# A change to a kernel

A Trainium2 kernel in raw Bass. Each change is traced through the code before it is run; then its result is given, and at the end why.

## The inputs

From the reference program:

~~~python
D_MODEL = 1024
BATCH = 1
SEQ = 1024
DEPTH = 1
PLE_DIM = 256
EPS = 1e-6
GLA_HEADS = 4
GLA_DK = 64
GLA_DV = 128
GLA_RANK = 16
GLA_TAU = 16.0
GLA_CHUNK = 64
GLA_WIDTH = GLA_HEADS * GLA_DV
NSA_HEADS = 8
NSA_KV_HEADS = 2
NSA_GROUP = NSA_HEADS // NSA_KV_HEADS
NSA_DH = 64
NSA_WIDTH = NSA_HEADS * NSA_DH
NSA_KVW = NSA_KV_HEADS * NSA_DH
CMP_LEN = 32
CMP_STRIDE = 16
CMP_HIDDEN = 2 * NSA_DH
SLC_BLOCK = 64
SLC_TOPN = 16
WINDOW = 512
Q_BLOCK = 128
N_BRANCH = 3
ROPE_THETA = 500000.0
ROPE_DIM = NSA_DH // 4
MIX_WIDTH = GLA_WIDTH + NSA_WIDTH
SPLIT_SIZES = [
    GLA_HEADS * GLA_DK,
    GLA_HEADS * GLA_DK,
    GLA_WIDTH,
    GLA_RANK,
    GLA_WIDTH,
    NSA_WIDTH,
    NSA_KVW, NSA_KVW,
    NSA_KVW, NSA_KVW,
    NSA_KVW, NSA_KVW,
    NSA_HEADS * N_BRANCH,
    NSA_WIDTH,
]
IN_WIDTH = int(sum(SPLIT_SIZES))
SPLIT_POINTS = [int(v) for v in np.cumsum(SPLIT_SIZES)[:-1]]
kernel_name = "hymba_gla_nsa_sandwich_ple"
_drawn_inputs = setup_inputs
def setup_inputs(seed: int = 0) -> dict:
    key = jax.random.key(seed)
    ks = jax.random.split(key, 24)
    f32 = jnp.float32
    def nrm(k, shape, scale):
        return jax.random.normal(k, shape, f32) * scale
    def gain(k, shape):
        return 1.0 + 0.01 * jax.random.normal(k, shape, f32)
    L = DEPTH
    return {
        "x": nrm(ks[0], (BATCH, SEQ, D_MODEL), 1.0),
        "p": nrm(ks[1], (DEPTH, BATCH, SEQ, PLE_DIM), 1.0),
        "pre_norm": gain(ks[2], (L, D_MODEL)),
        "w_in": nrm(ks[3], (L, D_MODEL, IN_WIDTH), D_MODEL ** -0.5),
        "gla_a_up": nrm(ks[4], (L, GLA_RANK, GLA_HEADS * GLA_DK), GLA_RANK ** -0.5),
        "gla_a_bias": nrm(ks[5], (L, GLA_HEADS * GLA_DK), 0.1),
        "gla_out_norm": gain(ks[6], (L, GLA_DV)),
        "cmp_pos_k": nrm(ks[7], (L, CMP_LEN, NSA_DH), 0.02),
        "cmp_w1_k": nrm(ks[8], (L, CMP_LEN * NSA_DH, CMP_HIDDEN), (CMP_LEN * NSA_DH) ** -0.5),
        "cmp_w2_k": nrm(ks[9], (L, CMP_HIDDEN, NSA_DH), CMP_HIDDEN ** -0.5),
        "cmp_pos_v": nrm(ks[10], (L, CMP_LEN, NSA_DH), 0.02),
        "cmp_w1_v": nrm(ks[11], (L, CMP_LEN * NSA_DH, CMP_HIDDEN), (CMP_LEN * NSA_DH) ** -0.5),
        "cmp_w2_v": nrm(ks[12], (L, CMP_HIDDEN, NSA_DH), CMP_HIDDEN ** -0.5),
        "w_out": nrm(ks[13], (L, MIX_WIDTH, D_MODEL), MIX_WIDTH ** -0.5),
        "post_norm": gain(ks[14], (L, D_MODEL)),
        "ple_proj": nrm(ks[15], (L, PLE_DIM, D_MODEL), PLE_DIM ** -0.5),
        "ple_gate": nrm(ks[16], (L, D_MODEL, D_MODEL), D_MODEL ** -0.5),
        "ple_norm": gain(ks[17], (L, D_MODEL)),
    }
def setup_inputs(seed=0):
    import zlib
    import numpy as np
    out = dict(_drawn_inputs(seed))
    spreads = {}
    factors = {'pre_norm': 4.432,
     'gla_out_norm': 46.924,
     'cmp_pos_k': 90.107,
     'cmp_pos_v': 157.159,
     'post_norm': 124.55,
     'ple_norm': 200.0,
     'gla_a_bias': 2.776}
    for name, (base, spread) in spreads.items():
        noise = np.random.default_rng([zlib.crc32(name.encode()), seed]).standard_normal(out[name].shape)
        drawn = base * np.exp(spread * noise) if base else spread * noise
        out[name] = __import__('jax').numpy.asarray(drawn.astype(out[name].dtype))
    for name, factor in factors.items():
        out[name] = (out[name] * factor).astype(out[name].dtype)
    return out
~~~

## The kernel

This version passes the check below. Parts that the changes do not touch are left out, as marked.

~~~python
from contextlib import ExitStack
import numpy as np
import concourse.bass as bass
from concourse import mybir
F32 = mybir.dt.float32
F32R = mybir.dt.float32r
BF16 = mybir.dt.bfloat16
U16 = mybir.dt.uint16
U32 = mybir.dt.uint32
ALU = mybir.AluOpType
ACT = mybir.ActivationFunctionType
FREE = mybir.AxisListType.X
P = 128
SEQ, DM = 1024, 1024
NT = SEQ // P
KD = DM // P
EPS = 1e-6
GH, GDK, GDV, RANK = 4, 64, 128, 16
# ... lines 19 to 32 left out
RROWS = 112
# ... lines 34 to 79 left out
def build_program(nc, a):
    chunks = chunk_plan()
    cidx = {c[0]: i for i, c in enumerate(chunks)}
    piece0 = [sum(c[2] for c in chunks[:i]) for i in range(len(chunks) + 1)]
    bank0 = [sum(c[3] for c in chunks[:i]) for i in range(len(chunks) + 1)]
    RAW, SPLIT = 3, 3
# ... lines 86 to 88 left out
    def region(kb):
        at = used[0]
        used[0] += int(kb * 1024)
        return at
    def sb(name, shape, dt, at):
        return nc.alloc_sbuf_tensor_at(name, shape, dt, offset=at)
# ... lines 95 to 97 left out
    R4 = region(22)
# ... lines 99 to 105 left out
    Wh = sb("w_hi", [P, SPLIT, 512], F32R, R2 + 6144)
    Wl = sb("w_lo", [P, SPLIT, 512], F32R, R2 + 12288)
# ... lines 108 to 118 left out
    AGW = sb("rank_w_lo48_hi", [P, KD, RROWS + 256], F32R, R3)
    AGL = sb("rank_w_lo256", [P, KD, 256], F32R, R3 + 11776)
# ... lines 121 to 134 left out
    def sm(name, shape, dt=F32, size=4):
# ... lines 136 to 138 left out
        at = small[0]
        small[0] += (n + 31) // 32 * 32
        assert small[0] <= R8 + int(7.9 * 1024)
        return sb(name, shape, dt, at)
# ... lines 143 to 162 left out
    HCT = sb("cmp_hT", [P, 2, 128], F32, R4)
    SC = sb("cmp_sig", [P, 2, P], F32, R4 + 1024)
    rrow = nc.dram_tensor("inv_rms_row", [1, SEQ], F32, kind="Internal").ap()
    GAU = sb("gla_a_up", [P, 256], F32, R4 + 20480)
    GGN = sb("gla_gain", [P, GDV], F32, R4 + 21504)
    GBI = sb("gla_bias", [P, 2], F32, R4 + 22016)
# ... lines 169 to 171 left out
    GB = sb("gla_b", [P, 2, SEQ], F32, R4 + 12288)
    XB = [sb(f"gla_x{i}", [P, 2, SEQ], F32, at) for i, at in enumerate((R7, R7 + 8192, R6))]
    ATT = sb("gla_att", [P, NT, GH, P], F32, R6 + 16384)
    GM = sb("gla_masks", [P, len(LEVELS), P], F32, R4 + 8192)
    DG = sb("gla_diag", [P, NT, GH], F32, R4 + 20480)
    GBL = sb("gla_decay_last", [P, 2, NT], F32, R4 + 22432)
    KTN = sb("gla_k_dec_tok", [P, NT, 256], F32, R7 + 8192)
    GS = sb("gla_state", [P, NT - 1, 2, P], F32, R4 + 12288)
# ... lines 180 to 185 left out
    PWN = sb("p_win", [P, 2, GRP, WT * P], F32, R4)
    PCM = sb("p_cmp", [P, 2, GRP, 64], F32, R4 + 20480)
# ... lines 188 to 203 left out
    GPO = sb("post_gain", [P, DM], F32, R4)
    GPL = sb("ple_gain", [P, DM], F32, R4 + 4096)
    TMP = sb("out_tmp", [P, 3, DM], F32, R4 + 8192)
    HTh = sb("hT_hi", [P, KD, SEQ], F32R, R1)
    HTl = sb("hT_lo", [P, KD, SEQ], F32R, R6)
    GATE = sb("ple_gate_e", [P, NT, DM], F32, R3)
# ... lines 210 to 215 stand in the diff
    PSUM = ctx.enter_context(nc.psum_tensor("psum", [P, 8, 512], F32))
    def bank(i):
        return PSUM[:, i, :]
    def sem(name):
        return ctx.enter_context(nc.semaphore(name))
# ... lines 221 to 248 left out
    s_wlo = sem("w_lo_made")
    s_wused = sem("w_used")
    s_bank = sem("bank_done")
# ... lines 252 to 332 left out
    s_hh = sem("h_made")
    s_htr = sem("h_turned")
    s_hhi = sem("hT_hi_made")
    s_hlo = sem("hT_lo_made")
    s_ptr = sem("p_turned")
# ... lines 338 to 343 stand in the diff
    s_tss = sem("last_sumsq")
    s_tr = sem("last_rms")
    s_to = sem("last_normed")
    s_ty = sem("last_gained")
# ... lines 348 to 351 left out
    plain = {"gv", "nq", "woA", "woB"}
    wide = {"woA", "woB", "pgA", "pgB", "ppA", "ppB"}
    def reader(c, b):
        name = chunks[c][0]
        if name in plain:
            return "A" if b % 2 == 0 else "D"
        return "A" if name in ("pgA", "pgB") else "D"
    order = [(c, b) for c in range(len(chunks)) for b in range(chunks[c][3])]
    read_count = {}
    n_read = {"A": 0, "D": 0}
    for c, b in order:
# ... lines 363 to 368 stand in the diff
        last = {reader(c, b): b for b in range(chunks[c][3])}
        for b in last.values():
            wait_read(eng, c, b)
    piece = [(c, k) for c in range(len(chunks)) for k in range(chunks[c][2])]
    def final_piece(c):
        return chunks[c][2] - (2 if chunks[c][0] in wide else 1)
    def place(c, b):
        col, t = divmod(b, 4)
        return t + 4 * (chunks[c][0][2] == "B"), slice(512 * col, 512 * col + 512)
    used_count = []
    for c, k in piece:
        used_count.append((used_count[-1] if used_count else 0) + (c > 0 and k < final_piece(c)))
    def wait_used(eng, i):
        c, k = piece[i]
        if k < final_piece(c):
            eng.wait_ge(s_wused, used_count[i])
        elif k == chunks[c][2] - 1:
            eng.wait_ge(s_bank, bank0[c + 1])
        else:
            eng.wait_ge(s_bank, bank0[c] + 4)
    def normed(t):
        return TMP[:, t]
    def w_hi(i):
        if i < KD:
# ... lines 393 to 405 stand in the diff
        return AGR[:, i] if i < KD else raw[:, i % RAW]
    def wait_loaded(eng, i):
        if i < KD:
            eng.wait_ge(s_ag[[lo <= i < hi for lo, hi in LOADS].index(True)], 48)
        else:
            eng.wait_ge(s_raw[i % RAW], 16 * ((i - KD) // RAW + 1))
    def turned_parts(u):
        lo, hi = GROUPS[min(u // 4, 2)]
        ks = [2 * (u % 4), 2 * (u % 4) + 1] if u < KD else [u - KD]
        return [(k, lo, hi, bank(3 + u % 5)[:, n * 256:n * 256 + (hi - lo) * P]) for n, k in enumerate(ks)]
# ... lines 416 to 418 left out
    def gla_out(t, h):
        at = t % 2 * 256 + h // 2 * P
        return bank(t // 2 * 2 + h % 2)[:, at:at + P]
# ... lines 422 to 431 left out
    EARLY = 2
# ... lines 433 to 443 left out
    for s, (kv, qt, br) in enumerate(steps):
# ... lines 445 to 448 left out
    for s_, (kv_, qt_, br_) in enumerate(steps):
# ... lines 450 to 460 left out
    for e_, (s_, g_) in enumerate(events):
# ... lines 462 to 468 left out
        score_freed[s_, g_] = sorted({last_in[b_] for b_ in taken_} - {None}, key=events.index)
# ... lines 470 to 488 left out
    def buffer_free(s):
        if s < 6:
            return 0
        late = EARLY <= s // 3 < EARLY + 2 and s % 3 == 1
# ... lines 493 to 498 left out
        return max(stacks.index(x) for x in need) + 1
# ... lines 500 to 502 left out
    def attention_timeline():
        ops, after = {}, {}
# ... lines 505 to 533 left out
        for u, (kind, _, half) in enumerate(stacks):
            before = [v for v in range(u) if stack_bank[v] == stack_bank[u]]
            late = 16 if u >= soon else 0
# ... lines 537 to 638 left out
        after = {op: [d for d in after[op] if d in ops] for op in ops}
# ... lines 640 to 651 left out
        def lay(backwards, rank, weight):
# ... lines 653 to 655 left out
            missing, ready = {op: len(needs[op]) for op in ops}, dict.fromkeys(ops, 0)
            end, line = {}, []
            heads = {kind: (kind, queue[kind].pop()) for kind in kinds if queue[kind]}
            while heads:
                best = None
                for kind, op in heads.items():
# ... lines 662 to 664 left out
                    at = max(free.get(eng, 0) - overlap.get(eng, 0), ready[op])
# ... lines 666 to 701 left out
    def _(sp):
# ... lines 703 to 706 left out
        def load_rank_pieces(n):
            lo, hi = LOADS[n]
            rows, w = slice(lo * P, hi * P), a["w_in"][0]
            for at, col, size in ((0, NG_, 32), (32, GA, RANK), (48, NKC, 256)):
                sp.dma_start(AGR[:, lo:hi, at:at + size],
                             w[rows, col:col + size].rearrange("(k p) c -> p k c", p=P)).then_inc(s_ag[n], 16)
        def load_piece(i):
            c, k = piece[i]
            name = chunks[c][0]
            if i >= KD + RAW:
                sp.wait_ge(s_wlo, i - RAW + 1)
# ... lines 718 to 722 left out
            if name[:2] in ("wo", "pg", "pp"):
                w = {"wo": a["w_out"], "pg": a["ple_gate"], "pp": a["ple_proj"]}[name[:2]][0]
# ... lines 725 to 728 left out
        def even_keys(pair, half):
            cols = slice(half * 512, half * 512 + 512)
            sp.wait_ge(s_qlo, stacks.index(("k", pair, half)) + 1)
# ... lines 732 to 752 left out
        sp.wait_ge(s_wlo, KD)
        for n, (w1, w2, pe) in enumerate((("cmp_w1_k", "cmp_w2_k", "cmp_pos_k"),
# ... lines 755 to 761 left out
        for i in range(KD + RAW, piece0[cidx["nzB"]] + RAW):
            load_piece(i)
            if i == piece0[cidx["gqk"]] + 6:
                sp.wait_ge(s_rt, 2)
                sp.dma_start(rrow, RT[0:1, :]).then_inc(s_rst, 16)
            if i == piece0[cidx["nzA"]] + 5:
# ... lines 768 to 770 left out
            if i == piece0[cidx["gv"]] + 4:
# ... lines 772 to 774 left out
        for kind, n in timeline:
            if kind == "load":
                load_piece(piece0[cidx["nzB"]] + n)
            elif kind == "wo_load":
                sp.wait_ge(s_qtr, len(stacks))
                load_piece(piece0[cidx["woA"]] + n)
            elif kind == "masks":
                sp.wait_ge(s_qtr, stacks.index(("q", 3, 0)) + 1)
                sp.dma_start(MK[:], a["masks"]).then_inc(s_mk, 16)
            elif kind == "even_keys":
# ... lines 785 to 794 stand in the diff
                sp.dma_start(PR[:], a["p"][0, 0].rearrange("(t p) d -> p t d", p=P)).then_inc(s_pin, 16)
            if 0 < n <= NT:
                sp.dma_start(H[:, n - 1], a["x"][0, (n - 1) * P:n * P, :]).then_inc(s_h, 16)
            elif n == NT + 1:
                sp.dma_start(GPO[:], a["post_norm"][0].partition_broadcast(P)).then_inc(s_gn, 16)
                sp.dma_start(GPL[:], a["ple_norm"][0].partition_broadcast(P)).then_inc(s_gn, 16)
        for t in (4, 5):
            sp.wait_ge(s_hh, t + 1)
# ... lines 803 to 814 left out
    def _(pe):
# ... lines 816 to 827 left out
        def project_rank(group, k):
            lo, hi = GROUPS[group]
            pe.wait_ge(s_wlo, k + 1)
# ... lines 831 to 838 left out
            if group and last:
                mm.then_inc(s_bank, 1)
            for m in (1, 2):
                wh = AGW[:, k, RROWS + P * (m - 1):RROWS + P * m]
                wl = AGL[:, k, P * (m - 1):P * m]
                pe.matmul(out(m, P), wh, xh, start=first, stop=False)
                pe.matmul(out(m, P), wh, xl, start=False, stop=False)
                mm = pe.matmul(out(m, P), wl, xh, start=False, stop=last)
                if group and last:
                    mm.then_inc(s_bank, 1)
# ... lines 849 to 875 left out
        for k in range(KD):
# ... lines 877 to 880 left out
                    pe.matmul(bank(6 + half), CT[:, C_ONE:C_ONE + 1].to_broadcast([P, P]),
                              DR[:, half].rearrange("p t j -> p (t j)"), start=True, stop=True).then_inc(s_rrow, 1)
            if k == 6:
                pe.wait_ge(s_gau, 48)
# ... lines 885 to 891 stand in the diff
            for k in range(kt):
                i = piece0[c] + k
                pe.wait_ge(s_wlo, i + 1)
                wh, wl = w_hi(i), w_lo(i)
                kk, col = divmod(k, 2) if name in wide else (k, 0)
# ... lines 897 to 902 stand in the diff
                        ready(b)
                    elif first and c > 0 and b < chunks[c - 1][3]:
                        wait_read(pe, c - 1, b)
                    if moving:
                        lo, hi = cuts[b if name in gate_bank else b // 2]
                        ts = slice(0, 512) if name in gate_bank else slice(b % 2 * 512, b % 2 * 512 + 512)
                        ops = ((wh[:, lo:hi], xh[:, ts]), (wh[:, lo:hi], xl[:, ts]), (wl[:, lo:hi], xh[:, ts]))
                        out = bank(gate_bank[name][b] if name in gate_bank else b)[0:hi - lo, :]
                    else:
                        t = place(c, b)[0] if name in wide else b
                        ts = slice(t * P, t * P + P)
                        ops = ((xh[:, ts], wh), (xh[:, ts], wl), (xl[:, ts], wh))
                        out = bank(b)
                    for n, (lhs, rhs) in enumerate(ops):
                        mm = pe.matmul(out, lhs, rhs, start=(first and n == 0), stop=(final and n == 2))
                    if final:
                        mm.then_inc(s_bank, 1)
                    if first and b in between:
                        between[b]()
                if not final:
                    mm.then_inc(s_wused, 1)
# ... lines 924 to 932 left out
        project("gqk", xt, after_ranks, begin=6)
# ... lines 934 to 937 left out
        def diagonal(t):
# ... lines 939 to 941 left out
            for ct in range(2):
                at = t * GH + 2 * ct
                mm = pe.matmul(bank(7)[:, at:at + 64], QKP[:, ct, t * P:(t + 1) * P],
# ... lines 945 to 996 left out
        def decay_level(lev, chunk):
# ... lines 998 to 1000 left out
            for half in range(2):
# ... lines 1002 to 1006 left out
                for i in range(4):
                    t = 4 * half + i
                    for ct in range(2):
                        for par in range(2):
                            r, at = slice(64 * par, 64 * par + 64), (2 * i + ct) * 64
# ... lines 1012 to 1017 left out
        def levels_read(lev):
            def ready(b):
                pe.wait_ge(s_cp, 2 * (lev - 1) + b // 2 - 1 if b >= 4 else 2 * lev + b // 2 + 1)
            return ready
        project("gv", xt, after_compression, first_order=(0, 1, 2, 3, 6, 4, 5, 7),
                between={b: diagonals(b) for b in (0, 1, 2, 3, 6)})
# ... lines 1024 to 1050 left out
        project("gz", xt, lambda b: pe.wait_ge(s_cp, 14) if b == 7 else pe.wait_ge(s_st, b + 1), begin=7)
# ... lines 1052 to 1069 left out
        project("nzA", xt, lambda b: pe.wait_ge(s_oge, gla_out_read(gate_bank["nzA"][b])))
        def gate_piece(k):
            c = cidx["nzB"]
            i = piece0[c] + k
            pe.wait_ge(s_wlo, i + 1)
            wh, wl = Wh[:, i % SPLIT], Wl[:, i % SPLIT]
            for b in range(4):
                at = gate_bank["nzB"][b]
                if k == 0 and at in gate_bank["nzA"]:
                    wait_read(pe, cidx["nzA"], gate_bank["nzA"].index(at))
                elif k == 0:
                    pe.wait_ge(s_oge, gla_out_read(at))
# ... lines 1082 to 1086 left out
        def gate_end(b):
            c = cidx["nzB"]
            out, cols = bank(gate_bank["nzB"][b]), slice(b * P, (b + 1) * P)
            for k in range(WHOLE, KD):
                i = piece0[c] + k
                if b == 0:
                    pe.wait_ge(s_wlo, i + 1)
                wh, wl = Wh[:, i % SPLIT], Wl[:, i % SPLIT]
# ... lines 1095 to 1097 left out
                if k == KD - 1:
                    mm.then_inc(s_bank, 1)
                elif b == 3:
                    mm.then_inc(s_wused, 1)
        def stack_turn(u):
# ... lines 1103 to 1106 left out
            elif half:
                wait_read(pe, cidx["nzB"], gate_bank["nzB"].index(stack_bank[u]))
            elif stack_bank[u] >= 4:
                pe.wait_ge(s_oge, gla_out_read(stack_bank[u]))
            else:
                wait_read(pe, cidx["nzA"], gate_bank["nzA"].index(stack_bank[u]))
# ... lines 1113 to 1161 left out
        def turn(u):
# ... lines 1163 to 1169 left out
            if u == 2:
                wait_read(pe, cidx["nzB"], gate_bank["nzB"].index(6))
# ... lines 1172 to 1176 left out
            else:
                for g in range(GRP):
                    at = head_column(g)
                    mm = pe.transpose(out[:, at:at + P], probs(s)[:, g, i * P:i * P + P], ident)
            mm.then_inc(s_pt, 1)
        def values(u):
# ... lines 1183 to 1189 left out
            elif first:
                wait_read(pe, cidx["nzB"], gate_bank["nzB"].index(7))
# ... lines 1192 to 1213 left out
        for kind, n in timeline:
# ... lines 1215 to 1230 left out
        def mixed(group):
            def tokens(k):
# ... lines 1233 to 1237 left out
            return tokens
# ... lines 1239 to 1243 left out
        project("woA", mixed(0), output_bank)
        pe.wait_ge(s_pin, 16)
        for u in range(4):
            wait_read(pe, cidx["woA"], 4 + u)
# ... lines 1248 to 1251 left out
        project("woB", mixed(1), lambda b: pe.wait_ge(s_pplo, b - 3) if b >= 4 else wait_read(pe, cidx["woA"], b))
        def turn_h(group):
            pe.wait_ge(s_hh, 4 * group + 4)
# ... lines 1255 to 1260 left out
        def turned_h(group):
            def tokens(k):
                pe.wait_ge(s_hlo, KD * group + k + 1)
                return HTh[:, k], HTl[:, k]
            return tokens
        def turned_p(k):
            return pTh[:, k], pTl[:, k]
        turn_h(0)
# ... lines 1269 to 1286 stand in the diff
    def _(act):
        chain = [0]
        def link(ins):
            chain[0] += 1
            ins.then_inc(s_a, 1)
            act.wait_ge(s_a, chain[0])
        act.wait_ge(s_const, 32)
        act.activation(first_table[:], CT[:, C_ONE:C_ONE + 2], ACT.Copy)
        act.wait_ge(s_gptr, 1)
        act.activation(gpre[:], bank(1)[:, 0:KD], ACT.Copy).then_inc(s_gpre, 1)
        act.wait_ge(s_gpre, 1)
        def split_hi(i):
# ... lines 1299 to 1305 stand in the diff
        def take_hi(u):
            act.wait_ge(s_xtr, u + 1)
            for k, lo, hi, ps in turned_parts(u):
                ins = act.activation(XTh[:, k, lo * P:hi * P], ps, ACT.Copy, scale=gpre[:, k:k + 1])
# ... lines 1310 to 1326 left out
        for k in range(SPLIT):
            split_hi(KD + k)
        for half in range(2):
            act.wait_ge(s_rrow, half + 1)
            act.activation(RT[:, half * 512:half * 512 + 512], bank(6 + half), ACT.Copy).then_inc(s_rt, 1)
# ... lines 1332 to 1338 stand in the diff
                    act.wait_ge(s_bank, done)
                    scale = st[:, 2, b:b + 1] if name in ("gv", "nq") else 1.0
                    if name == "gv":
                        out = GV[:, b]
                    elif name == "nq":
                        act.wait_ge(s_kdec, 1)
                        out = NQ[:, b].rearrange("p h d -> p (h d)")
                    else:
                        t, cols = place(c, b)
                        out = MIX[:, t, cols]
                    act.activation(out, ps, ACT.Copy, scale=scale).then_inc(s_eva, 1)
                elif name == "kv3":
                    act.wait_ge(s_bank, done)
                    v = ps.rearrange("p (r w c) -> p r w c", r=2, w=2)
                    act.activation(KSW[:, b].rearrange("p (r c) d -> p r (c d)", r=2), v[:, :, 0], ACT.Copy,
                                   scale=st[:, 2, b:b + 1])
                    act.activation(VS[:, b, :, :, 0:DH], v[:, :, 1].rearrange("p r (c d) -> p r c d", c=2),
                                   ACT.Copy, scale=st[:, 2, b:b + 1]).then_inc(s_vhi, 1)
                elif name == "gz":
                    act.wait_ge(s_bank, done)
                    if b >= 2:
                        wait_read(act, c, b - 2)
                    else:
                        act.wait_ge(s_cp, 2 * len(LEVELS))
                    act.activation(SG[:, b % 2], ps, ACT.Sigmoid, scale=st[:, 2, b:b + 1]).then_inc(s_sig, 1)
                elif name == "nzA":
                    gate_sigmoid(0, b)
                elif name in ("pgA", "pgB"):
                    act.wait_ge(s_bank, done)
                    t, cols = place(c, b)
                    act.activation(GATE[:, t, cols], ps, ACT.Sigmoid).then_inc(s_eva, 1)
# ... lines 1370 to 1400 left out
        def keys_to_tokens():
            act.wait_ge(s_qdec, 1)
            for w in range(4):
                act.wait_ge(s_kt, w + 1)
                act.activation(KTN[:, 2 * w:2 * w + 2].rearrange("p t c -> p (t c)"), bank(w),
                               ACT.Copy).then_inc(s_ktn, 1)
        def gla_outputs():
            for t in range(NT):
                act.wait_ge(s_o, t // 2 * 2 + 2)
                act.activation(GV[:, t].rearrange("p (c r v) -> p c r v", c=2, r=2), gla_out_tile(t),
                               ACT.Copy).then_inc(s_oge, 1)
# ... lines 1412 to 1419 left out
        def split_chunk(name, between, start=0):
# ... lines 1421 to 1430 left out
        act.activation(CB[:], bank(7)[:, 0:2], ACT.Copy).then_inc(s_cbr, 1)
# ... lines 1432 to 1459 left out
        split_hi(piece0[cidx["nzB"]])
        split_hi(piece0[cidx["nzB"]] + 1)
        read_out(cidx["nzA"])
        def stack_hi(u):
            kind, h, half = stacks[u]
            act.wait_ge(s_qtr, u + 1)
            cols, ps = slice(half * 512, half * 512 + 512), bank(stack_bank[u])
            if kind == "q":
                for par in range(2):
                    ins = act.activation(QS[0:64, 2 * h + par, cols], ps[64 * par:64 * par + 64], ACT.Copy)
            elif kind == "k":
                ins = act.activation(k_hi(2 * h + 1)[:, cols], ps, ACT.Copy)
            else:
                ins = act.activation(KC1[:, :, 0:NCMP], ps[:, 0:P].rearrange("p (c j) -> p c j", c=2)[:, :, 0:NCMP],
                                     ACT.Copy)
# ... lines 1475 to 1482 left out
        def compressed_low(s):
# ... lines 1484 to 1490 left out
            act.activation(probs(s)[:, :, 0:NCMP], low, ACT.Copy).then_inc(s_clow, 1)
# ... lines 1492 to 1495 left out
        def tile_hi(u):
# ... lines 1497 to 1501 left out
            elif u < 3:
                act.wait_ge(s_wlo, piece0[cidx["nzB"] + 1])
            else:
                act.wait_ge(s_bank, bank0[cidx["nzB"] + 1])
            act.activation(PTh[:, u % 4, 0:w], bank(4 + u % TRING)[:, 0:w], ACT.Copy).then_inc(s_phi, 1)
        def output_half(j):
# ... lines 1508 to 1510 left out
            act.activation(OB[:], bank(7)[64:128], ACT.Copy).then_inc(s_ob, 1)
        def z_hi(u):
            act.wait_ge(s_mtr, u + 1)
            act.activation(MGh[:, u % 4, u // 4 * 512:u // 4 * 512 + 512], bank(u % 4), ACT.Copy).then_inc(s_mhi, 1)
        for kind, n in timeline:
            if kind == "z_hi":
                z_hi(n)
            elif kind == "wo_hi":
                split_hi(piece0[cidx["woA"]] + n)
# ... lines 1520 to 1529 left out
            elif kind == "gate_hi":
                split_hi(piece0[cidx["nzB"]] + n)
            elif kind == "gate_sig":
                for b in range(4):
                    gate_sigmoid(1, b)
            elif kind == "stack_hi":
                stack_hi(n)
        def squares(x, t, total, done):
            act.activation(SQ[:, t % 2], x[:, t], ACT.Square, accum_out=total[:, 0, t:t + 1]).then_inc(done, 1)
# ... lines 1539 to 1545 stand in the diff
        def turn_p():
            for u in range(4):
                act.wait_ge(s_ptr, u + 1)
                act.activation(pTh[:, u // 2, u % 2 * 512:u % 2 * 512 + 512], bank(4 + u),
                               ACT.Copy).then_inc(s_pphi, 1)
# ... lines 1551 to 1554 left out
        def turn_h(group):
            for k in range(KD):
                act.wait_ge(s_htr, KD * group + k + 1)
                act.activation(HTh[:, k, 512 * group:512 * group + 512], bank(k), ACT.Copy).then_inc(s_hhi, 1)
        def gate_squares():
            for t in range(4):
                wait_read(act, cidx["ppA"], 4 + t)
                squares(GATE, t, st2, s_ess)
        def split_nsa():
            act.wait_ge(s_nend, 2 * NT)
            for m in range(4):
# ... lines 1566 to 1578 stand in the diff
                act.wait_ge(s_te, 2 * t + half + 1)
                if t >= 2:
# ... lines 1581 to 1586 stand in the diff
            pool.tensor_scalar(mean_eps, total, 1.0 / n, EPS, ALU.mult, ALU.add).then_inc(s_mean, 1)
            mean_count[0] += 1
            pool.wait_ge(s_mean, mean_count[0])
            pool.tensor_tensor(out, mean_eps, CT[:, C_HALF:C_HALF + 1].to_broadcast([P, width]),
                               ALU.pow).then_inc(done, 1)
        mean_count = [0]
        pool.wait_ge(s_const, 32)
        def x_rms(group):
            ts = slice(4 * group, 4 * group + 4)
            pool.wait_ge(s_a, sum(t < ts.stop for t in SUM_ACT))
            pool.wait_ge(s_ssq_d, sum(t < ts.stop for t in SUM_DVE))
            inverse_rms(st[:, 1, ts], st[:, 2, ts], st[:, 0, ts], DM, 4, s_rms)
        def split_lo(i):
            c, k = piece[i]
            w = chunks[c][4]
            pool.wait_ge(s_whi, i + 1)
            if i < KD:
                pool.tensor_tensor(AGW[:, i, 0:48], AGR[:, i, 0:48], AGW[:, i, RHI:RROWS].bitcast(F32), ALU.subtract)
                pool.tensor_tensor(AGL[:, i], AGR[:, i, 48:304], AGW[:, i, RROWS:].bitcast(F32),
                                   ALU.subtract).then_inc(s_wlo, 1)
                return
            pool.tensor_tensor(w_lo(i)[:, 0:w], w_in(i)[:, 0:w],
                               w_hi(i)[:, 0:w].bitcast(F32), ALU.subtract).then_inc(s_wlo, 1)
# ... lines 1610 to 1614 left out
        def gla_rms(half):
            ts = slice(4 * GH * half, 4 * GH * half + 4 * GH)
            pool.wait_ge(s_og, 4 * half + 4)
            inverse_rms(GSS[:, 1, ts], GSS[:, 2, ts], GSS[:, 0, ts], GDV, 4 * GH, s_orms)
# ... lines 1619 to 1626 left out
        for i in range(piece0[cidx["nzB"]] + 2):
# ... lines 1628 to 1631 left out
            c, k = piece[i]
            if (chunks[c][0], k) in decayed:
                decay_keys(decayed[chunks[c][0], k])
            if chunks[c][0] == "nzA" and k == 3:
# ... lines 1636 to 1647 left out
        def compressed_less_max(s):
            x = probs(s)[:, :, 0:NCMP]
            pool.wait_ge(s_csum, compressed_count(s))
            pool.tensor_tensor(x, x, NM[:, GRP * s:GRP * s + GRP].unsqueeze(2).to_broadcast([P, GRP, NCMP]),
                               ALU.subtract).then_inc(s_csub, 1)
# ... lines 1653 to 1675 left out
        for kind, n in timeline:
            if kind == "gate_lo":
                split_lo(piece0[cidx["nzB"]] + n)
            elif kind == "wo_lo":
                split_lo(piece0[cidx["woA"]] + n)
# ... lines 1681 to 1693 left out
                gated_output(n)
            elif kind == "gates":
                gates(n)
            elif kind == "cscale":
# ... lines 1698 to 1705 stand in the diff
                    pool.wait_ge(total, n)
                    ts = slice(n - 4, n)
                    inverse_rms(stats[:, 1, ts], stats[:, 2, ts], stats[:, 0, ts], DM, 4, done)
        def last_rms(t):
            ts = slice(4 + t, 5 + t)
            pool.wait_ge(s_tss, 2 * t + 2)
            pool.tensor_scalar(st2[:, 1, ts], st2[:, 0, ts], st2[:, 1, ts], EPS, ALU.add, ALU.add).then_inc(s_mean, 1)
            mean_count[0] += 1
            pool.wait_ge(s_mean, mean_count[0])
            pool.tensor_tensor(st2[:, 2, ts], st2[:, 1, ts], CT[:, C_HALF:C_HALF + 1], ALU.pow).then_inc(s_tr, 1)
# ... lines 1716 to 1726 left out
    def _(dve):
# ... lines 1728 to 1741 left out
        def take_lo(u):
            dve.wait_ge(s_xhi, u + 1)
            for k, lo, hi, ps in turned_parts(u):
                cols = slice(lo * P, hi * P)
                ins = dve.scalar_tensor_tensor(XTl[:, k, cols], ps, gpre[:, k:k + 1], XTh[:, k, cols].bitcast(F32),
                                               ALU.mult, ALU.subtract)
# ... lines 1748 to 1766 left out
        def read_out(c, banks=None):
            name = chunks[c][0]
            for b in banks or range(chunks[c][3]):
                ps, done = bank(b), bank0[c] + b + 1
                mine = reader(c, b) == "D"
                if not mine:
                    continue
                if name in plain:
                    dve.wait_ge(s_bank, done)
                    if name in ("gv", "nq"):
                        out = GV[:, b] if name == "gv" else NQ[:, b].rearrange("p h d -> p (h d)")
                        dve.tensor_scalar(out, ps, st[:, 2, b:b + 1], None, ALU.mult).then_inc(s_evd, 1)
                        continue
                    t, cols = place(c, b)
                    dve.tensor_copy(MIX[:, t, cols], ps).then_inc(s_evd, 1)
                elif name == "gqk":
                    dve.wait_ge(s_bank, done)
                    cols = slice(b % 2 * 512, b % 2 * 512 + 512)
                    dve.scalar_tensor_tensor(GQK[:, b // 2, cols], ps, GDK ** -0.5 if b < 4 else 1.0, RT[:, cols],
# ... lines 1786 to 1794 left out
                elif name == "ag":
                    half, m = divmod(b, 3)
                    cols = slice(half * 512, half * 512 + 512)
                    dve.wait_ge(s_bank, done)
# ... lines 1799 to 1814 left out
                elif name in ("ppA", "ppB"):
                    dve.wait_ge(s_bank, done)
                    t, cols = place(c, b)
                    g = GATE[:, t, cols]
                    dve.tensor_tensor(g, ps, g, ALU.mult).then_inc(s_evd, 1)
# ... lines 1820 to 1847 left out
        def level_diff(lev):
# ... lines 1849 to 1852 left out
            dve.tensor_tensor(x[:].rearrange("p c (n z) -> p (c n) z", z=z), b2,
                              b2[:, :, z // 2 - 1:z // 2].to_broadcast([P, 2 * SEQ // z, z]),
                              ALU.subtract).then_inc(s_dec_d, 1)
# ... lines 1856 to 1912 left out
        for ct in range(2):
            for t in range(NT):
                ts = slice(t * P, (t + 1) * P)
# ... lines 1916 to 1943 left out
        dve.tensor_tensor(XB[2][:].rearrange("p c (t j) -> p (c t) j", j=P),
                          b3[:, :, P - 1:P].to_broadcast([P, 2 * NT, P]), b3, ALU.subtract).then_inc(s_ddk, 1)
# ... lines 1946 to 1985 left out
        def gate_z(half, b):
            name, cols = ("nzA", "nzB")[half], slice(half * 512, half * 512 + 512)
            dve.wait_ge(s_bank, bank0[cidx[name]] + b + 1)
# ... lines 1989 to 1993 left out
        def stack_lo(u):
            kind, h, half = stacks[u]
            dve.wait_ge(s_qhi, u + 1)
            cols, ps = slice(half * 512, half * 512 + 512), bank(stack_bank[u])
# ... lines 1998 to 2052 left out
        def tile_lo(u):
# ... lines 2054 to 2056 left out
            if u < 4:
                dve.wait_ge(s_bank, bank0[cidx["nzB"] + 1])
            dve.tensor_tensor(PTl[:, u % 4, 0:w], bank(4 + u % TRING)[:, 0:w], PTh[:, u % 4, 0:w].bitcast(F32),
                              ALU.subtract).then_inc(s_plo, 1)
# ... lines 2061 to 2074 left out
        def z_lo(u):
            cols = slice(u // 4 * 512, u // 4 * 512 + 512)
            dve.wait_ge(s_mhi, u + 1)
            dve.tensor_tensor(MGl[:, u % 4, cols], bank(u % 4), MGh[:, u % 4, cols].bitcast(F32),
                              ALU.subtract).then_inc(s_mlo, 1)
        for kind, n in timeline:
# ... lines 2081 to 2096 left out
        for m in range(4):
            dve.wait_ge(s_nhi, m + 1)
            dve.tensor_tensor(MNl[:, m], NZ[:, m], MNh[:, m].bitcast(F32), ALU.subtract).then_inc(s_nlo, 1)
        def add_normed(x, t, stats, gain, done):
            link(dve.scalar_tensor_tensor(TMP[:, t % 3], x[:, t], stats[:, 2, t:t + 1], gain[:],
                                          ALU.mult, ALU.mult))
            dve.tensor_tensor(H[:, t], H[:, t], TMP[:, t % 3], ALU.add).then_inc(done, 1)
        def make_h(group):
            dve.wait_ge(s_hr, group + 1)
            for t in range(4 * group, 4 * group + 4):
                add_normed(MIX, t, st, GPO, s_hh)
        def turn_h(group):
            for k in range(KD):
                cols = slice(group * 512, group * 512 + 512)
                dve.wait_ge(s_hhi, KD * group + k + 1)
                dve.tensor_tensor(HTl[:, k, cols], bank(k), HTh[:, k, cols].bitcast(F32),
                                  ALU.subtract).then_inc(s_hlo, 1)
        read_out(cidx["woA"])
        for u in range(4):
            cols = slice(u % 2 * 512, u % 2 * 512 + 512)
            dve.wait_ge(s_pphi, u + 1)
            dve.tensor_tensor(pTl[:, u // 2, cols], bank(4 + u), pTh[:, u // 2, cols].bitcast(F32),
                              ALU.subtract).then_inc(s_pplo, 1)
# ... lines 2120 to 2122 left out
        read_out(cidx["woB"])
        turn_h(0)
        make_h(1)
        turn_h(1)
        read_out(cidx["ppA"])
        dve.wait_ge(s_er, 1)
        for t in range(4):
# ... lines 2130 to 2146 stand in the diff
                cols = slice(512 * half, 512 * half + 512)
                dve.scalar_tensor_tensor(H[:, 4 + t, cols], y[:, cols], st2[:, 2, 4 + t:5 + t], H[:, 4 + t, cols],
                                         ALU.mult, ALU.add).then_inc(s_tf, 1)
        dve.wait_ge(s_eo, 4)
        for t in range(4):
            last_e(t, 0)
# ... lines 2153 to 2159 stand in the diff
        "cmp_w2_k", "cmp_pos_v", "cmp_w1_v", "cmp_w2_v", "w_out", "post_norm", "ple_proj", "ple_gate",
        "ple_norm"]
def kernel(**inputs):
    import numpy as _np
# ... lines 2164 to 2177 left out
~~~

## The check

Each version is built for the chip and then run in the instruction-level simulator with its race detector on. The run must end, and the outputs must be finite and agree with the reference within bounds. A version can fail by a data race, a semaphore race, a deadlock, NaN or inf, wrong values, a read of memory that it has not written, or a refusal by the build. The simulator fills memory that was never written with NaN and refuses most reads of bytes that still belong to an earlier tile.

## Change 1, to the kernel above

~~~diff
--- before.py
+++ after.py
@@ -210,6 +210,8 @@
     SQ = sb("squares", [P, 2, DM], F32, R5 + 8192)
     PR = sb("p_tok", [P, NT, PLE], F32, R5)
     WX = sb("w_last", [P, 2, 2, 512], F32R, R5)
+    WXR = [sb(f"w_last_raw{j}", [P, 512], F32, at) for j, at in enumerate((R4 + 20480, R4))]
+    EX = sb("w_third_last", [P, 2, 512], F32R, R4)
     YL = sb("gained_last", [P, DM], F32, R4)
     pTh = sb("pT_ple_hi", [P, 2, SEQ], F32R, R7)
     pTl = sb("pT_ple_lo", [P, 2, SEQ], F32R, R7 + 8192)
@@ -338,6 +340,9 @@
     s_pphi = sem("p_hi_made")
     s_pplo = sem("p_lo_made")
     s_ess = sem("e_sumsq")
+    s_lastraw = sem("w_last_raw_in")
+    s_lasthi = sem("w_last_hi_made")
+    s_lastlo = sem("w_last_lo_made")
     s_er = sem("e_rms")
     s_eo = sem("out_made")
     s_te = sem("last_e_made")
@@ -363,6 +368,14 @@
         e = reader(c, b)
         n_read[e] += 1
         read_count[c, b] = n_read[e]
+    last_banks = [("g", b) for b in (0, 1, 2, 4, 5, 6)] + [("p", 4 * half + t) for t in range(3) for half in range(2)] \
+        + [("g", 3), ("g", 7), ("p", 3), ("p", 7)]
+    gate_order = [b for kind, b in last_banks if kind == "g"]
+    before_last = read_count[cidx["pgB"], 0] - 1
+    for b in gate_order:
+        read_count[cidx["pgB"], b] = before_last + gate_order.index(b) + 1
+    def last_done(kind, b):
+        return bank0[cidx["pgB"]] + last_banks.index((kind, b)) + 1
     def wait_read(eng, c, b):
         eng.wait_ge(s_eva if reader(c, b) == "A" else s_evd, read_count[c, b])
     def wait_chunk_read(eng, c):
@@ -393,13 +406,11 @@
             return AGW[:, i, RHI:]
         if 0 <= i - piece0[cidx["woA"]] < 2:
             return WEh[i - piece0[cidx["woA"]]][:]
-        late = i - (len(piece) - 2)
-        return Wh[:, i % SPLIT] if late < 0 else WX[:, late, 0]
+        return EX[:, 0] if i == len(piece) - 3 else Wh[:, i % SPLIT]
     def w_lo(i):
         if 0 <= i - piece0[cidx["woA"]] < 2:
             return WEl[i - piece0[cidx["woA"]]][:]
-        late = i - (len(piece) - 2)
-        return Wl[:, i % SPLIT] if late < 0 else WX[:, late, 1]
+        return EX[:, 1] if i == len(piece) - 3 else Wl[:, i % SPLIT]
     def w_in(i):
         if 0 <= i - piece0[cidx["woA"]] < 2:
             return WE[i - piece0[cidx["woA"]]][:]
@@ -785,10 +796,15 @@
                 even_keys(n % 2, n // 2)
             elif kind == "odd_keys":
                 odd_keys(n % 2, n // 2)
-        for i in range(piece0[cidx["woA"]] + 2, len(piece)):
+        for i in range(piece0[cidx["woA"]] + 2, len(piece) - 2):
             if i < piece0[cidx["woA"]] + 2 + RAW:
                 sp.wait_ge(s_pv, max(u for u in range(len(units)) if u % 4 == i % RAW) + 1)
             load_piece(i)
+            if i == piece0[cidx["pgB"]] + 4:
+                sp.dma_start(WXR[0][:], a["ple_proj"][0, P:2 * P, 0:512]).then_inc(s_lastraw, 16)
+            if i == piece0[cidx["pgB"]] + 6:
+                sp.wait_ge(s_hh, NT)
+                sp.dma_start(WXR[1][:], a["ple_proj"][0, P:2 * P, 512:1024]).then_inc(s_lastraw, 16)
             n = i - piece0[cidx["woA"]] - RAW
             if n == 1:
                 sp.wait_ge(s_pv, len(units))
@@ -885,7 +901,7 @@
                 for ct in range(2):
                     wait_read(pe, cidx["ag"], ct)
                     rank_up(0, ct)
-        def project(name, tokens, ready=None, begin=0, first_order=None, between={}):
+        def project(name, tokens, ready=None, begin=0, first_order=None, between={}, leave=()):
             c = cidx[name]
             _, moving, kt, banks, _ = chunks[c]
             cuts = [(m * P, (m + 1) * P) for m in range(4)]
@@ -897,6 +913,8 @@
                 first, final = kk == 0, k >= final_piece(c)
                 xh, xl = tokens(kk)
                 for b in range(4 * col, 4 * col + 4) if name in wide else range(banks):
+                    if final and b in leave:
+                        continue
                     if first:
                         b = first_order[b] if first_order else (b + begin) % banks
                     if first and ready:
@@ -1269,18 +1287,32 @@
         project("pgA", turned_h(0), lambda b: pe.wait_ge(s_hlo, b + 1))
         turn_h(1)
         project("ppA", turned_p, lambda b: pe.wait_ge(s_hlo, KD + b + 1))
-        project("pgB", turned_h(1))
+        project("pgB", turned_h(1), leave=(3, 7))
+        def last_gate_tile():
+            for half in range(2):
+                i, out = piece0[cidx["pgB"]] + 2 * (KD - 1) + half, bank(4 * half + 3)
+                ts = slice((NT - 1) * P, NT * P)
+                pe.matmul(out, HTh[:, KD - 1, ts], w_hi(i), start=False, stop=False)
+                pe.matmul(out, HTh[:, KD - 1, ts], w_lo(i), start=False, stop=False)
+                pe.matmul(out, HTl[:, KD - 1, ts], w_hi(i), start=False, stop=True).then_inc(s_bank, 1)
         c = cidx["ppB"]
         for t in range(4):
+            if t == 3:
+                last_gate_tile()
             for half, kk in ((0, 0), (0, 1), (1, 0), (1, 1)):
                 i, b = piece0[c] + 2 * kk + half, 4 * half + t
                 if kk == 0:
                     wait_read(pe, cidx["pgB"], b)
-                pe.wait_ge(s_wlo, i + 1)
+                if kk:
+                    pe.wait_ge(s_lastlo, half + 1)
+                    wh, wl = WX[:, half, 0], WX[:, half, 1]
+                else:
+                    pe.wait_ge(s_wlo, i + 1)
+                    wh, wl = w_hi(i), w_lo(i)
                 ts = slice((4 + t) * P, (5 + t) * P)
-                pe.matmul(bank(b), pTh[:, kk, ts], w_hi(i), start=(kk == 0), stop=False)
-                pe.matmul(bank(b), pTh[:, kk, ts], w_lo(i), start=False, stop=False)
-                mm = pe.matmul(bank(b), pTl[:, kk, ts], w_hi(i), start=False, stop=(kk == 1))
+                pe.matmul(bank(b), pTh[:, kk, ts], wh, start=(kk == 0), stop=False)
+                pe.matmul(bank(b), pTh[:, kk, ts], wl, start=False, stop=False)
+                mm = pe.matmul(bank(b), pTl[:, kk, ts], wh, start=False, stop=(kk == 1))
                 if kk == 1:
                     mm.then_inc(s_bank, 1)
     @block.scalar
@@ -1299,7 +1331,7 @@
             c, k = piece[i]
             w = chunks[c][4]
             wait_loaded(act, i)
-            if i >= KD + SPLIT and i < len(piece) - 2 and not 0 <= i - piece0[cidx["woA"]] < 2:
+            if i >= KD + SPLIT and i < len(piece) - 3 and not 0 <= i - piece0[cidx["woA"]] < 2:
                 own = 0 <= i - SPLIT - piece0[cidx["woA"]] < 2
                 wait_used(act, i - SPLIT - 2 * own)
             act.activation(w_hi(i)[:, 0:w], w_in(i)[:, 0:w], ACT.Copy).then_inc(s_whi, 1)
@@ -1332,7 +1364,8 @@
         def read_out(c, banks=None):
             name = chunks[c][0]
             for b in banks or range(chunks[c][3]):
-                ps, done = bank(b), bank0[c] + b + 1
+                ps = bank(b)
+                done = last_done("g", b) if name == "pgB" else bank0[c] + b + 1
                 mine = reader(c, b) == "A"
                 out = None
                 if name in plain and mine:
@@ -1539,7 +1572,7 @@
             act.wait_ge(done, t + 1)
         def output_work(name, between, start=0):
             c = cidx[name]
-            for k in range(start, chunks[c][2]):
+            for k in range(start, chunks[c][2] - 2 * (name == "ppB")):
                 split_hi(piece0[c] + k)
                 for job in between.get(k, ()):
                     job()
@@ -1566,13 +1599,16 @@
                 if m == 2:
                     wait_used(act, piece0[cidx["woA"]] + 1)
                 act.activation(MNh[:, m], NZ[:, m], ACT.Copy).then_inc(s_nhi, 1)
+        def split_last(j):
+            act.wait_ge(s_lastraw, 16 * (j + 1))
+            act.activation(WX[:, j, 0], WXR[j][:], ACT.Copy).then_inc(s_lasthi, 1)
         output_work("woA", {3: [split_nsa]}, start=2)
         output_work("woB", {1: [lambda: read_out(cidx["woA"]), turn_p], 3: [lambda: mix_squares(0)]})
         output_work("pgA", {1: [lambda: read_out(cidx["woB"]), lambda: turn_h(0)], 3: [lambda: mix_squares(1)]})
         output_work("ppA", {1: [lambda: read_out(cidx["pgA"]), lambda: turn_h(1)]})
-        output_work("pgB", {3: [gate_squares]})
-        output_work("ppB", {2: [lambda: read_out(cidx["pgB"], range(4))]})
-        read_out(cidx["pgB"], range(4, 8))
+        output_work("pgB", {3: [gate_squares], 9: [lambda: split_last(0)], 12: [lambda: split_last(1)]})
+        output_work("ppB", {})
+        read_out(cidx["pgB"], (0, 1, 2, 4, 5, 6))
         for t in range(4):
             for half in range(2):
                 cols = slice(512 * half, 512 * half + 512)
@@ -1581,6 +1617,8 @@
                     act.wait_ge(s_tss, 2 * t + half - 3)
                 act.activation(SQ[:, t % 2, cols], GATE[:, 4 + t, cols], ACT.Square, scale=DM ** -0.5,
                                accum_out=st2[:, half, 4 + t:5 + t]).then_inc(s_tss, 1)
+                if t == 2:
+                    read_out(cidx["pgB"], (3 + 4 * half,))
     @block.gpsimd
     def _(pool):
         def inverse_rms(mean_eps, out, total, n, width, done):
@@ -1698,8 +1736,13 @@
                 compressed_scale(n)
             elif kind == "scale":
                 scale_pool(n)
-        for i in range(piece0[cidx["woA"]] + 2, len(piece)):
+        for i in range(piece0[cidx["woA"]] + 2, len(piece) - 2):
             split_lo(i)
+            if i - piece0[cidx["pgB"]] in (9, 12):
+                j = (9, 12).index(i - piece0[cidx["pgB"]])
+                pool.wait_ge(s_lasthi, j + 1)
+                pool.tensor_tensor(WX[:, j, 1], WXR[j][:], WX[:, j, 0].bitcast(F32),
+                                   ALU.subtract).then_inc(s_lastlo, 1)
             for name, stats, total, n, done in (("woB", st, s_hss, 4, s_hr), ("pgA", st, s_hss, 8, s_hr),
                                                 ("pgB", st2, s_ess, 4, s_er)):
                 if i == piece0[cidx[name]] + 5:
@@ -2130,17 +2173,19 @@
             add_normed(GATE, t, st2, GPL, s_eo)
         def last_e(t, half):
             cols = slice(512 * half, 512 * half + 512)
-            dve.wait_ge(s_bank, bank0[cidx["ppB"]] + 2 * t + half + 1)
+            dve.wait_ge(s_bank, last_done("p", 4 * half + t))
             g = GATE[:, 4 + t, cols]
             dve.tensor_tensor(g, bank(4 * half + t), g, ALU.mult).then_inc(s_te, 1)
         def last_out(t):
             dve.wait_ge(s_tr, t + 1)
             dve.scalar_tensor_tensor(normed(t)[:], GATE[:, 4 + t], st2[:, 2, 4 + t:5 + t], GPL[:],
                                      ALU.mult, ALU.mult).then_inc(s_to, 1)
-        def last_tile(t):
+        def last_gained(t):
             y = (TMP[:, 2], YL[:])[t - 2]
             dve.wait_ge(s_te, 2 * t + 2)
             dve.tensor_tensor(y, GATE[:, 4 + t], GPL[:], ALU.mult).then_inc(s_ty, 1)
+        def last_tile(t):
+            y = (TMP[:, 2], YL[:])[t - 2]
             dve.wait_ge(s_ty, t - 1)
             dve.wait_ge(s_tr, t + 1)
             for half in range(2):
@@ -2153,7 +2198,10 @@
             last_e(t, 1)
             if t in (1, 2):
                 last_out(t - 1)
+            if t == 2:
+                last_gained(2)
         last_tile(2)
+        last_gained(3)
         last_tile(3)
     ctx.close()
 _INS = ["x", "p", "pre_norm", "w_in", "gla_a_up", "gla_a_bias", "gla_out_norm", "cmp_pos_k", "cmp_w1_k",
~~~

### Trace

1. The diff, in order.
- Buffers: `WXR[0]` at R4+20480, `WXR[1]` at R4 (2048 bytes each), `EX` at R4 (4096 bytes).
- Three semaphores: `s_lastraw`, `s_lasthi`, `s_lastlo`.
- `last_banks`, a reordered `read_count` for pgB, and `last_done`.
- `w_hi`/`w_lo`: piece L-3 (L = `len(piece)`) goes to `EX`; the late `WX` case goes.
- SP: the loop stops at L-2; two DMAs fill `WXR`, both on `s_lastraw`.
- PE: `leave=(3, 7)`, `last_gate_tile`, and ppB second-half weights from `WX`.
- ACT: the wait exemption starts at L-3; `done` by `last_done`; `split_last`; gate banks 3 and 7 read at t=2.
- Pool: loop to L-2, low parts of `WX` after pgB pieces 9 and 12.
- DVE: `last_e` by `last_done`; `last_tile` divided, with `last_gained`.

2. Piece numbers. ppB has four pieces, L-4..L-1; pgB has sixteen, L-20..L-5, with final pieces L-6 and L-5. `Wh` has three slots. L-3 would fall in L-6's slot, which `last_gate_tile` still reads, so it goes to `EX`. L-4 falls in L-7's slot, and `wait_used(L-7)` is pgB k=13, below `final_piece` 14, so it waits on `s_wused`. L-2 and L-1 never enter `Wh`, so L-5's slot survives. The weight ring closes.

3. Is the `s_bank` order right? PE with k=14 finishes banks 0, 1, 2 and with k=15 banks 4, 5, 6: six increments. Then t=0 gives p0, p4; t=1 p1, p5; t=2 p2, p6; then g3, g7, p3, p7. `last_banks` lists exactly this, 16 entries, equal to 8+8. `wait_used` no longer waits for `bank0[pgB]+4`, since L-3 is exempt.

4. Are ACT's bank reads in count order? ACT reads 0, 1, 2, 4, 5, 6, then 3 after t=2 half 0 and 7 after t=2 half 1. `gate_order` gives 3 and 7 ranks 7 and 8, matching. PE waits for the read of bank 3 before p3. ACT reaches that read after `s_te` 5, which DVE's `last_e(2, 0)` supplies from p2, issued before the last gate tile. DVE's `last_out(1)` needs `s_tr` 2, from `s_tss` 4, from ACT's t=1. No cycle appears.

5. R4 lifetimes. `WXR[1]` overlays `GPO`. SP executes `sp.wait_ge(s_hh, NT)` with NT=8, and each `s_hh` increment is on the add that follows the `GPO` multiply, linked. Closed. `WXR[0]` starts where `TMP` ends (8192+12288=20480) and ends at 22528, the 22 KiB region's end. `PCM` lived there in attention, whose end SP has seen through `s_pv` at `len(units)`; readers in left-out lines are not judged.

6. `EX[:, 0]` covers the bytes of `WXR[1]`. Can ACT's split of L-3 overwrite them while Pool still subtracts? `load_piece(L-3)` waits `s_wlo` for L-5, meaning pieces through L-6 (pgB k=14) are split. Pool's `WX[:, 1, 1]` subtraction precedes its pieces 13 and 14 on its in-order queue, each core working in order on its own partitions. ACT then waits for that load. Ordered. `EX`'s low half meets only retired `GPO` bytes.

7. `YL` also sits at R4. `last_gained(3)` waits `s_te` 8, so p7 is complete and all `EX` matmuls are behind it. `s_ty` goes 1 at `last_gained(2)`, 2 at `last_gained(3)`; `last_tile` waits 1 and 2. `TMP[:, 2]` was last read by DVE before `dve.wait_ge(s_eo, 4)`. Clean.

8. `WX` overlays `PR`. It is now written at pgB k=9; PE's turns of `PR` are confirmed by ACT's `s_ptr` waits in `turn_p`, during woB. Columns: ppB k=2 is `kk`=1, column 0, so rows P:2P and columns 0:512 for j=0 are right, as is j=1.

9. The semaphore `s_lastraw`. SP issues the first copy after `load_piece(pgB+4)` with `.then_inc(s_lastraw, 16)`, and the second after `load_piece(pgB+6)` with the same increment. ACT waits `act.wait_ge(s_lastraw, 16 * (j + 1))`: 16 for j=0, 32 for j=1. Is the first copy known complete, or the wait for 16 already passed, when the second is issued? Between them SP waits on `s_wlo` for pgB+3 and pgB+4 and on `s_hh` for 8. None depends on `s_lastraw`.

10. The first consumer is `split_last(0)`, after `split_hi(pgB+9)`. Piece 9 is itself loaded later than 6 by SP's program order, so in the usual schedule both copies have been issued when the wait for 16 is evaluated. The Trainium skill's page on DMA says that a copy's increments come from up to 16 engines finishing independently, that issue on one queue does not order completions, and that two DMAs in flight sharing one semaphore let a 16·(k+1) wait pass on the later copy's increments. Thus the value 16 can be composed of 15 from the first and 1 from the second, while part of `WXR[0]` has not landed.

11. Could a side path order it? Piece 7's load waits `s_wlo` for pgB+5, which concerns raw-slot semaphores only. Nothing but ACT's two waits observes `s_lastraw`. The existing ring keeps one semaphore per slot, `s_raw[i % RAW]`, and reuses it only after the old contents were consumed through `s_wlo`; `s_ag` uses one per load group and waits for the full 48. The new pair has neither arrangement. The wait for 32 is sound; the wait for 16 is not.

12. Other new pairs: `s_lasthi` comes from ACT alone and `s_lastlo` from Pool alone, both in order, so waits for 1 and 2 are unambiguous. The bank order, ring slots, R4 overlays and queue waits all close. What remains is an intermediate wait on a semaphore raised by two unordered DMAs. It is structural, independent of timing, and a race detector should report it as a semaphore race before any value is affected. The residual doubt is whether the detector treats two copies of one queue as ordered.

Verdict before the run: it fails with a semaphore race (chance of passing: 22 in 100).

### Result

The version passed the check.

## Why change 1 passed

A near version read memory that it had not written, or went out of bounds:

~~~text
RuntimeError: Attempt to read data for sbuf tensor ple_gate_e_142 (id: 99) accessed memory that's potentially conflicting with
  - mixed_136 (line 94, 
~~~

From that version to this one (the hunks that bear on the fault; 11 others are left out):

~~~diff
--- before.py
+++ after.py
@@ -1587,6 +1608,6 @@
         output_work("ppA", {1: [lambda: read_out(cidx["pgA"]), lambda: turn_h(1)]})
         output_work("pgB", {3: [gate_squares], 9: [lambda: split_last(0)], 12: [lambda: split_last(1)]})
-        output_work("ppB", {2: [lambda: read_out(cidx["pgB"], range(4))]})
-        read_out(cidx["pgB"], range(4, 8))
+        output_work("ppB", {})
+        read_out(cidx["pgB"], (0, 1, 2, 4, 5, 6))
         for t in range(4):
             for half in range(2):
@@ -1597,4 +1618,6 @@
                 act.activation(SQ[:, t % 2, cols], GATE[:, 4 + t, cols], ACT.Square, scale=DM ** -0.5,
                                accum_out=st2[:, half, 4 + t:5 + t]).then_inc(s_tss, 1)
+                if t == 2:
+                    read_out(cidx["pgB"], (3 + 4 * half,))
     @block.gpsimd
     def _(pool):
~~~

The easiest place to break was the first read of `GATE[:, 4 + t, cols]`. `output_work` now loops over `range(start, chunks[c][2] - 2 * (name == "ppB"))`, which for ppB's four pieces is k = 0 and 1. The near version still hung `read_out(cidx["pgB"], range(4))` on key 2. `between.get(k, ())` never asks for that key, so the job vanished. ACT then read out only banks 4 to 7, the columns 512:1024.

Those increments of `s_eva` also met PE's wait for bank 0, which only counts. PE finished p0, and DVE's `last_e(0, 0)` multiplied by columns 0:512 of `GATE[:, 4]`, which no instruction had written. The message names `ple_gate_e` as read over bytes of `mixed`; that `last_e(0, 0)` is the reader is likely.

This version passes `{}` to ppB and calls `read_out(cidx["pgB"], (0, 1, 2, 4, 5, 6))` outright. Banks 3 and 7 follow with `read_out(cidx["pgB"], (3 + 4 * half,))`. All eight banks are therefore written, in the order of `gate_order`, so each `wait_read` before a ppB matmul stands for its own bank. DVE's `last_done("p", ...)` follows that matmul. The deciding rule, that every byte is written through the tensor that is read before it is read, and does not still belong to an earlier one, comes from the check and the message.

The trace in hindsight. Steps 9 to 12 went wrong as a forecast. They took `act.wait_ge(s_lastraw, 16 * (j + 1))`, met by two copies on one semaphore, for something the checker must report. That was assumed; the pass shows only that this checker does not report it here.

The DMA page does describe the general hazard: increments of a second copy in flight can fill a wait for 16. Whether it can happen here the pass does not settle (not run on a chip). Step 10 even understated it with "in the usual schedule". ACT has first passed `wait_loaded` for pgB piece 9, which SP issues after the second copy, so both copies are always issued by then. Step 11 missed that this same wait is a side path. Piece 9's load is a later copy than both. The DMA page says that each engine's increment lands only after every earlier write from that engine. If the load of piece 9 and the first copy both run on all 16 engines, as the page gives for 128-partition tiles, `WXR[0]` has landed before ACT evaluates the wait for 16. The load's own lines are left out, so this is inferred, but the claim that the wait for 16 is unsound was not established.

No step examined the shortened `output_work` range. Step 1 omitted it, although the removed `{2: [...]}` entry beside the new range 0, 1 showed that a job at key 2 would be lost. Step 4 did list the six banks and the late reads of 3 and 7 correctly, which closes the risk without naming it.

To carry over. When a loop that fires jobs by index is shortened, check that every job's key is still reached, and that a counting wait is met by the read-out it stands for. A hazard from a skill page, such as an intermediate wait on a semaphore shared by two DMAs, is not by itself evidence that this checker reports it.
